# A change to a kernel

A Trainium2 kernel in raw Bass. Each change is traced through the code before it is run; then its result is given, and at the end why.

## The inputs

From the reference program:

~~~python
D_MODEL = 1024
BATCH = 1
SEQ = 256
DEPTH = 2
DEC_BATCH = 8
DEC_SEQ = 8
PAST_LEN = 2048
PAGE_SIZE = 128
GM_WIDTH = 1024
GM_GROUPS = 4
GM_GROUP_DIM = GM_WIDTH // GM_GROUPS
GM_CHUNK = 128
HG_HEADS = 8
HG_DK = 128
HG_DV = 128
HG_WIDTH = HG_HEADS * HG_DK
HG_CHUNK = 64
D_FF = 2816
N_EXPERTS = 8
TOP_K = 2
D_FF_EXPERT = 2816
N_DENSE = (DEPTH + 1) // 2
N_MOE = DEPTH // 2
IN_COLS = 2 * GM_WIDTH + 4 * HG_WIDTH + 2 * D_MODEL
EPS = 1e-6
kernel_name = "hybrid_gmlp_hgrn2_decoder_step"
_drawn_inputs = setup_inputs
def setup_inputs(seed: int = 0) -> dict:
    key = jax.random.key(seed)
    ks = jax.random.split(key, 40)
    nrm = lambda k, shape, s: jax.random.normal(k, shape, jnp.float32) * s
    d = D_MODEL
    return {
        "x_prompt": nrm(ks[0], (BATCH, SEQ, d), 1.0),
        "x_sample": nrm(ks[1], (DEC_BATCH, DEC_SEQ, d), 1.0),
        "c_prompt": nrm(ks[2], (BATCH, d), 1.0),
        "c_sample": nrm(ks[3], (DEC_BATCH, d), 1.0),
        "state_hgrn": nrm(ks[4], (DEPTH, DEC_BATCH, HG_HEADS, HG_DK, HG_DV), 0.5),
        "w_in": nrm(ks[5], (DEPTH, d, IN_COLS), d ** -0.5),
        "gm_ln_w": 1.0 + nrm(ks[6], (DEPTH, GM_WIDTH), 0.02),
        "gm_ln_b": nrm(ks[7], (DEPTH, GM_WIDTH), 0.02),
        "gm_ws": nrm(ks[8], (DEPTH, GM_GROUPS, GM_CHUNK, GM_CHUNK), GM_CHUNK ** -0.5),
        "gm_bs": 1.0 + nrm(ks[9], (DEPTH, GM_GROUPS, GM_CHUNK), 0.02),
        "hg_lb_raw": nrm(ks[10], (DEPTH, HG_WIDTH), 0.5),
        "hg_norm_w": 1.0 + nrm(ks[11], (DEPTH, HG_DV), 0.02),
        "w_branch_a": nrm(ks[12], (DEPTH, GM_WIDTH, d), GM_WIDTH ** -0.5),
        "w_branch_b": nrm(ks[13], (DEPTH, HG_WIDTH, d), HG_WIDTH ** -0.5),
        "w_out": nrm(ks[14], (DEPTH, d, d), d ** -0.5),
        "w_ada": nrm(ks[15], (DEPTH, d, 6 * d), 0.5 * d ** -0.5),
        "b_ada": nrm(ks[16], (DEPTH, 6 * d), 0.02),
        "norm_pre_mix": 1.0 + nrm(ks[17], (DEPTH, d), 0.02),
        "norm_post_mix": 1.0 + nrm(ks[18], (DEPTH, d), 0.02),
        "norm_pre_ffn": 1.0 + nrm(ks[19], (DEPTH, d), 0.02),
        "norm_post_ffn": 1.0 + nrm(ks[20], (DEPTH, d), 0.02),
        "w_ffn_gate": nrm(ks[21], (N_DENSE, d, D_FF), d ** -0.5),
        "w_ffn_up": nrm(ks[22], (N_DENSE, d, D_FF), d ** -0.5),
        "w_ffn_down": nrm(ks[23], (N_DENSE, D_FF, d), D_FF ** -0.5),
        "w_router": nrm(ks[24], (N_MOE, d, N_EXPERTS), d ** -0.5),
        "b_router": nrm(ks[25], (N_MOE, N_EXPERTS), 0.01),
        "w_exp_gate": nrm(ks[26], (N_MOE, N_EXPERTS, d, D_FF_EXPERT), d ** -0.5),
        "w_exp_up": nrm(ks[27], (N_MOE, N_EXPERTS, d, D_FF_EXPERT), d ** -0.5),
        "w_exp_down": nrm(ks[28], (N_MOE, N_EXPERTS, D_FF_EXPERT, d), D_FF_EXPERT ** -0.5),
    }
def setup_inputs(seed=0):
    import zlib
    import numpy as np
    out = dict(_drawn_inputs(seed))
    spreads = {}
    factors = {'gm_ln_w': 7.736,
     'gm_ln_b': 8.885,
     'gm_bs': 10.394,
     'hg_norm_w': 3.793,
     'norm_post_mix': 2.731,
     'norm_post_ffn': 3.095,
     'b_router': 2.852}
    for name, (base, spread) in spreads.items():
        noise = np.random.default_rng([zlib.crc32(name.encode()), seed]).standard_normal(out[name].shape)
        drawn = base * np.exp(spread * noise) if base else spread * noise
        out[name] = __import__('jax').numpy.asarray(drawn.astype(out[name].dtype))
    for name, factor in factors.items():
        out[name] = (out[name] * factor).astype(out[name].dtype)
    return out
~~~

## The kernel

This version passes the check below. Parts that the changes do not touch are left out, as marked.

~~~python
from contextlib import ExitStack
import numpy as np
import concourse.bass as bass
from concourse import mybir
F32 = mybir.dt.float32
F32R = mybir.dt.float32r
I32 = mybir.dt.int32
U8 = mybir.dt.uint8
U32 = mybir.dt.uint32
ALU = mybir.AluOpType
ACT = mybir.ActivationFunctionType
AX = mybir.AxisListType
P = 128
D = 1024
KD = D // P
TP = 256
NS, LS = 8, 8
TS = NS * LS
T = TP + TS
SEQS = 1 + NS
# ... lines 21 to 26 left out
DEPTH = 2
EPS = 1e-6
CW = 256
LEVELS = [1, 2, 4, 8, 16, 32, 64]
ADA_TILES = 6 * KD
EXTRA = 4
JOBS = NE + EXTRA
GROUPS = [(0, 512), (1024, 512), (2048, 384)]
# ... lines 35 to 38 left out
def side_units():
# ... lines 40 to 45 left out
    plan, number = {}, 0
# ... lines 47 to 58 left out
def tile_at(t):
    c0, w = GROUPS[t // 2]
# ... lines 61 to 64 left out
RIDES = {("ga", 0): [(0, "o", 0), (9, "norm", 0)],
# ... lines 66 to 70 left out
         ("gb", 2): [(0, "read", 6), (4, "read", 7), (10, "step", 12), (12, "step", 13)],
         ("gb", 3): [(1, "norm", 4), (6, "step", 14), (10, "step", 15)]}
# ... lines 73 to 76 left out
BASE = {}
GU_BASE, DOWN_BASE = 44, 66
for _l in range(DEPTH):
    for _n, _p in enumerate(PARTS):
        BASE[_l, _p] = _l * 70 + 4 * _n
CHUNKS = 70 + 44
ADA_FIRST = 2 * KD
ADA_N = 10
# ... lines 85 to 114 stand in the diff
    return n - min(max(n - DIRECT.start, 0), len(DIRECT))
def unit_columns(n):
    kind, what = UNITS[n]
    return 2 * CW if kind == "weight" and DOWN_BASE <= what[0] < DOWN_BASE + 4 and what[1] == 5 else UW
C_ID, C_IOTA, C_TRI, C_UPPER, C_SEQ, C_IOTA8, C_N = 0, 128, 256, 384, 512, 520, 528
def constants():
    c = np.zeros((P, C_N), np.float32)
    i = np.arange(P)
    c[:, C_ID:C_ID + P] = np.eye(P)
# ... lines 124 to 134 left out
class Seen:
    def __init__(self, eng):
        self.eng, self.n = eng, {}
    def next(self, sem):
        self.n[id(sem)] = self.n.get(id(sem), 0) + 1
        self.eng.wait_ge(sem, self.n[id(sem)])
# ... lines 141 to 144 left out
    def step(self, ins, sem):
        ins.then_inc(sem, 1)
        self.next(sem)
def build(nc, a, out):
    ctx = ExitStack()
    with ctx:
        sems = {}
        def sem(name):
            if name not in sems:
                sems[name] = ctx.enter_context(nc.semaphore(name))
            return sems[name]
        low = (nc.sbuf_base + 31) // 32 * 32
        def at(name, shape, dt, offset):
            return nc.alloc_sbuf_tensor_at(name, shape, dt, offset=low + offset, align_bytes=16)
        RING = 0
        O_X = 73728
        O_H1 = O_X + 10240
        HLB = 4 * (KD * T + 64)
        O_H2 = O_H1 + 2 * HLB
        O_F = O_H2 + 2 * HLB
        O_Q = O_F + 12288
        O_K = O_Q + 10240
        O_I = O_K + 10240
        O_V = O_I + 12288
# ... lines 169 to 189 left out
        GB = at("gb", [P, KD, T], F32, O_H2 + HLB)
        FG = at("fg", [P, HEADS, T], F32, O_F)
        KTM = at("ktm", [P, TT, D], F32, O_F)
        OT = at("ot", [P, 512], F32, O_F)
        OSQ = at("osq", [P, 512], F32, O_F + 2048)
        OS = at("os", [P, HEADS, TS], F32, O_F + 4096)
# ... lines 196 to 199 left out
        STB = at("stb", [P, 2, HEADS, P], F32, O_H2)
        IT = at("it", [P, TT, D], F32, O_I)
        VT = at("vt", [P, TT, D], F32, O_V)
# ... lines 203 to 209 stand in the diff
        IM = at("im", [P, 3, 512], F32, RING + 67584)
        PRH = at("prh", [P, KF, T], F32R, O_F)
        PRL = at("prl", [P, KF, T], F32R, O_F + 4 * KF * T)
        XTM = at("xtm", [P, TT, D], F32, O_I)
        CT = at("ct", [SEQS, D], F32, O_Q)
        VR = at("vr", [P, 2, P], F32, O_K)
        HMH = at("hmh", [P, TT, D], F32R, O_H1)
        HML = at("hml", [P, TT, D], F32R, O_H1 + 12288)
        XEH = at("xeh", [P, KD, P], F32R, O_H1 + 24576)
        XEL = at("xel", [P, KD, P], F32R, O_H1 + 28672)
        HT2 = at("ht2", [P, KD, T], F32, O_I)
        GTH = at("gth", [P, KF, P], F32R, O_I)
        GTL = at("gtl", [P, KF, P], F32R, O_I + 11264)
# ... lines 223 to 249 left out
        XI = at("xi", [1, 8], I32, R0 + 1824)
# ... lines 251 to 258 stand in the diff
        VEC = at("vec", [P, 2, P], F32, o + 7104)
        CS = at("cs", [P, KD, 2, ADA_N], F32R, O_M + 18656)
        RST = at("rst", [P, 512], F32, o + 8416)
        RSTD = at("rstd", [P, 512], F32, o + 10464)
        AM = at("am", [P, KD, SEQS], F32, o + 12512)
# ... lines 264 to 273 left out
        PS = ctx.enter_context(nc.psum_tensor("ps", [P, 8, 512], F32))
# ... lines 275 to 280 left out
        ada_src = [a["w_ada"][l].rearrange("(k p) n -> p k n", p=P) for l in range(DEPTH)]
# ... lines 282 to 284 left out
        raw_in = [sem(f"raw_in{n}") for n in range(RAW_UNITS)]
        hi_made, lo_made = sem("hi_made"), sem("lo_made")
        unit_used = sem("unit_used")
        psum_out = sem("psum_out")
        ada_made, rows_out, turned = sem("ada_made"), sem("rows_out"), sem("turned")
        aux_in, aux_out = sem("aux_in"), sem("aux_out")
# ... lines 291 to 302 left out
        def hm_unit(t, k, number):
            n = P if k < 4 else TS
            return t[0:n, k // 2, 512 * (k % 2):512 * (k % 2) + 512], PS[0:n, 4 + number % 2, :]
# ... lines 306 to 309 left out
        def state(s):
# ... lines 311 to 320 stand in the diff
                    q, part = what
                    l, c0 = 2 * q // ADA_TILES, 2 * q % ADA_TILES * P
                    src = ada_src[l][:, 4 * part:4 * part + 4, c0:c0 + CW]
                else:
                    c, part = what
                    if GU_BASE <= c < DOWN_BASE:
                        i, j = (c - GU_BASE) // 2, (c - GU_BASE) % 2
                        src = (gate_src, up_src)[j][:, 4 * part:4 * part + 4, i * CW:(i + 1) * CW]
                    elif DOWN_BASE <= c < DOWN_BASE + 4:
                        k = c - DOWN_BASE
                        src = down_src[:, 4 * part:min(4 * part + 4, KF), k * CW:(k + 1) * CW]
                    else:
                        l = 0 if c < GU_BASE else 1
                        p, k = PARTS[(c - 70 * l) // 4], c % 70 % 4 if l == 0 else (c - 70) % 4
                        w, c0 = wide[l, p]
                        src = w[:, 4 * part:4 * part + 4, c0 + k * CW:c0 + (k + 1) * CW]
                if n >= RAW_UNITS - 1:
# ... lines 338 to 345 stand in the diff
                u = wu[bass.ds(e, 1)].rearrange("e (k p) n -> p (e k) n", p=P)
                d = wd[bass.ds(e, 1)].rearrange("e (k p) n -> p (e k) n", p=P)
                for n in range(PAIRS):
                    if not (first and n < RAW_RING - 1):
                        sp.wait_ge(m_used, job * PAIRS + (n - RAW_RING + 2))
                    for j in range(2):
                        if n < GPAIRS:
                            (c0, w), k = GROUPS[n // KD], n % KD
                            src = (g, u)[j][:, k:k + 1, c0:c0 + 2 * w]
# ... lines 355 to 357 left out
                        sp.dma_start(MRAW[:, n % RAW_RING, 2 * w * j:2 * w * (j + 1)].unsqueeze(1),
                                     src).then_inc(m_raw[n % RAW_RING], 16)
            sp.wait_ge(unit_used, len(UNITS))
            sp.wait_ge(psum_out, CHUNKS)
# ... lines 362 to 364 left out
            sp.wait_ge(sem("routed"), 1)
# ... lines 366 to 370 left out
            for n in range(HI_RING):
                sp.wait_ge(m_used, extra * PAIRS + (NE * PAIRS + n - RAW_RING + 2))
                for j in range(2):
                    sp.dma_start(MRAW[:, n, D * j:D * (j + 1)], wg[0, 0:P, 0:D]).then_inc(m_raw[n], 16)
        @block.vector
        def _(dve):
# ... lines 377 to 379 left out
            def lo_until(n):
                while made_lo[0] < min(n, len(UNITS)):
# ... lines 382 to 388 left out
                    if u == DIRECT.stop:
                        dve.wait_ge(unit_used, u)
                    V.tensor_tensor(WLO[:, (u - 1) % RAW_UNITS, 0:w], RAW[:, u % RAW_UNITS, 0:w],
                                    WHI[:, u % HI_UNITS, 0:w].bitcast(F32), ALU.subtract).then_inc(lo_made, 1)
                    made_lo[0] += 1
            def modulation(q, n, src):
                V.tensor_tensor(MOD[:, 2 * q:2 * q + 2 * n, :], src,
                                VEC[:, 0, 2 * q:2 * q + 2 * n].unsqueeze(2).broadcast_to([P, 2 * n, SEQS]), ALU.add)\
                    .then_inc(ada_made, n)
            def turned_out(at_):
# ... lines 399 to 404 stand in the diff
            x = [0]
            def aux():
                see.next(aux_in)
# ... lines 408 to 414 left out
            def stats_dve(n, size, tiles):
# ... lines 416 to 418 left out
                see.next(std_made)
                st(V.reciprocal(RSTD[:, 0:n], RST[:, 0:n]))
            def seq(m):
                return m[:, :, 1:SEQS].unsqueeze(3).broadcast_to([P, m.shape[1], NS, LS])
# ... lines 423 to 426 left out
            def pre_norm_dve(l, w, sh, sc, parts, with_stats=True, lows=None):
                if with_stats:
                    dve.wait_ge(x_ready, see.n[id(x_ready)])
                dve.wait_ge(ada_made, (sc + KD) // 2)
                st(V.scalar_tensor_tensor(AM[:, :, :], MOD[:, sc:sc + KD, :], 1.0,
# ... lines 432 to 437 stand in the diff
                    if lows is not None:
                        lo_until(lows)
                    stats_dve(T, D, KD)
                def half(h):
# ... lines 442 to 445 left out
                def low_samples(h):
                    ks = slice(4 * h, 4 * h + 4)
                    see.next(sem("h_hi"))
                    V.tensor_tensor(v3(parts[1])[:, ks, TP:T], ht[:, ks, TP:T],
                                    v3(parts[0])[:, ks, TP:T].bitcast(F32), ALU.subtract)
                def low(d):
                    dve.wait_ge(sem("xr_made"), made[d])
                    see.next(sem("h_hi"))
# ... lines 454 to 471 left out
            def gate_dve(l, w, g):
                dve.wait_ge(ada_made, (g + KD) // 2)
# ... lines 474 to 503 left out
            see.step(V.tensor_copy(CSF[:, :, :], cs), sem("csf_made"))
            see.step(V.memset(CS[:, :, :, SEQS:ADA_N].bitcast(F32), 0.0), sem("cs_made"))
            see.step(V.tensor_copy(CS[:, :, 0, 0:SEQS], cs), sem("cs_made"))
            V.tensor_tensor(CS[:, :, 1, 0:SEQS], cs, CS[:, :, 0, 0:SEQS].bitcast(F32), ALU.subtract).then_inc(aux_out, 1)
# ... lines 508 to 528 left out
            def first_modulation(i):
# ... lines 530 to 532 left out
                dve.wait_ge(ada_made, i + 1)
# ... lines 534 to 549 left out
            for i in range(4):
# ... lines 551 to 554 left out
                see.next(sem("h_hi"))
                V.tensor_tensor(v3(H1L)[:, ks, TP:T], HT[:, ks, TP:T], v3(H1H)[:, ks, TP:T].bitcast(F32), ALU.subtract)
                for d in range(2 * i, 2 * i + 2):
                    see.next(sem("h_hi"))
                    V.scalar_tensor_tensor(v3(H1L)[:, d, 0:TP], HT[:, d, 0:TP], MOD[:, d, 0:1],
                                           v3(H1H)[:, d, 0:TP].bitcast(F32), ALU.add, ALU.subtract).then_inc(operand, 1)
                if i >= 2:
                    lo_until(ADA_FIRST + i - 1)
            see.next(sem("lb_exp"))
# ... lines 564 to 569 left out
            lo_until(ADA_FIRST + HI_UNITS)
            for l in range(DEPTH):
                if l:
                    pre_norm_dve(l, 0, ADA_TILES * l, ADA_TILES * l + 8, (H1H, H1L), with_stats=(l > 0),
# ... lines 574 to 579 stand in the diff
                    ins = V.tensor_scalar(KK[:, h, :], KK[:, h, :], OML[:, l, h:h + 1], None, ALU.mult)
                ins.then_inc(sem("k_ready"), 1)
                see.next(sem("k_ready"))
# ... lines 583 to 599 left out
                def level(n):
# ... lines 601 to 630 left out
                    see.next(sem("level_made"))
                dve.wait_ge(psum_out, BASE[l, "q"] + 4)
                see.next(sem("sc_zero"))
# ... lines 634 to 652 left out
                for k in range(4):
# ... lines 654 to 665 left out
                    if k == 1:
                        see.next(sem("vstd_made"))
# ... lines 668 to 684 left out
                for k in range(4):
                    c = BASE[l, "u"] + k
                    dve.wait_ge(psum_out, c + 1)
                    if k:
                        see.next(sem("a_lo"))
                    see.next(sem("mixed"))
                    see.step(V.tensor_tensor(T2[:, :, :], T1[:, 0], PS[:, 4:6, 0:T], ALU.mult), sem("a_made"))
                    see.next(sem("a_hi"))
# ... lines 693 to 699 left out
                see.next(sem("a_lo"))
# ... lines 701 to 734 left out
                def o_norm(dst, src, g):
                    stats_dve(512, P, 1)
                    st(V.tensor_tensor(dst, src, RSTD[:, :].rearrange("p (h t) -> p h t", h=dst.shape[1]), ALU.mult))
                    see.step(V.scalar_tensor_tensor(dst, dst, VEC[:, 1, 80 + l:81 + l], g, ALU.mult, ALU.mult),
                             sem("on_made"))
# ... lines 740 to 784 left out
                for d in range(0, KD, 2):
                    see.next(sem("h_hi"))
# ... lines 787 to 789 left out
                for k in range(4):
# ... lines 791 to 794 left out
                    dve.wait_ge(unit_used, ENDS[c])
# ... lines 796 to 800 left out
                    see.next(sem("merged_hi"))
# ... lines 802 to 806 left out
                gate_dve(l, 16, ADA_TILES * l + 16)
# ... lines 808 to 812 left out
                pre_norm_dve(l, 32, ADA_TILES * l + 24, ADA_TILES * l + 32, (H1H, H1L) if l == 0 else None,
                             lows=ENDS[BASE[l, "O"] + 3] + HI_UNITS - 1)
                after(BASE[l, "O"] + 3)
                if l == 0:
                    states_stored(dve, 0)
# ... lines 818 to 823 stand in the diff
                        V.tensor_tensor(T2[:, :, :], T1[:, 0], T1[:, 1], ALU.mult).then_inc(sem("ffn_prod"), 1)
# ... lines 825 to 828 left out
                    gate_dve(l, 48, ADA_TILES * l + 40)
                    for k in range(4):
# ... lines 831 to 837 stand in the diff
                    post_norm_dve(c)
# ... lines 839 to 846 left out
            def choose(job):
                for t in range(TT):
                    V.tensor_scalar(PM[:, t, :], CF[:, C_IOTA:C_IOTA + P], POSJ[:, t, bass.ds(job, 1)], None,
# ... lines 850 to 852 left out
            def hm_low(i):
                aux()
                dst, src = hm_unit(HML, HM_ORDER[i], x[0] - 1)
                see.next(sem("hm_hi"))
# ... lines 857 to 864 left out
            see.next(sem("lg_in"))
# ... lines 866 to 883 left out
            see.next(sem("top_exp"))
# ... lines 885 to 890 left out
            see.next(sem("pos_in"))
# ... lines 892 to 897 left out
            V.tensor_copy(WJ[:, :, 0:NE], WT[:, :, :])
# ... lines 899 to 904 stand in the diff
            V.memset(SW[:, :], 0.0).then_inc(y_made, 1)
            def tables(part):
# ... lines 907 to 910 left out
                else:
                    st(V.tensor_copy(XF[:, 4:5], CNT[:, 5, NE - 1:NE]))
                    V.tensor_copy(XI[0:1, 0:5], XF[0:1, 0:5]).then_inc(sem("routed"), 1)
                    see.next(sem("routed"))
# ... lines 915 to 1007 left out
        def _(act):
# ... lines 1009 to 1011 left out
            def hi_until(n):
                while made_hi[0] < min(n, len(UNITS)):
                    u, w = made_hi[0], unit_columns(made_hi[0])
                    act.wait_ge(raw_in[u % RAW_UNITS], 16 * (u // RAW_UNITS + 1))
# ... lines 1016 to 1018 left out
                    if u >= HI_UNITS:
                        act.wait_ge(unit_used, DIRECT.start if 0 <= u - DIRECT.stop < HI_UNITS else u - HI_UNITS + 1)
                    A.activation(WHI[:, u % HI_UNITS, 0:w], RAW[:, u % RAW_UNITS, 0:w], ACT.Copy).then_inc(hi_made, 1)
                    made_hi[0] += 1
            def rows_done(at_):
                if at_ in ROWS_AT:
                    q = ROWS_AT[at_]
                    act.wait_ge(unit_used, ROWS_UNIT[q] + 2)
# ... lines 1027 to 1034 stand in the diff
                    act.wait_ge(sq_used, nsq[0] - 3)
                A.activation(square_slot(nsq[0]), src, ACT.Square).then_inc(sq_made, 1)
                nsq[0] += 1
            def root(n):
                see.next(ms_made)
                A.activation(RST[:, 0:n], RST[:, 0:n], ACT.Sqrt).then_inc(std_made, 1)
            def out_chunk(c, k):
                j = k % 2
                if k == 3:
                    A.activation(ROOT1[:, :], ONES[:, 0:1], ACT.Sqrt)
                act.wait_ge(unit_used, ENDS[c])
                for m in range(2):
                    square(PS[:, 2 * j + m, 0:T])
                if k < 3:
                    A.activation(SA[:, 2 * k:2 * k + 2, :], PS[:, 2 * j:2 * j + 2, 0:T], ACT.Copy).then_inc(psum_out, 1)
                else:
                    see.next(sem("gate_made"))
                    root(T)
                    for m in range(2):
                        A.activation(SA[:, 2 * k + m, 0:TP], PS[:, 2 * j + m, 0:TP], ACT.Copy,
                                     scale=AM[:, 2 * k + m, 0:1])
# ... lines 1056 to 1067 stand in the diff
                        see.next(sem("hs_made"))
                        A.activation(v3(parts)[:, d:d + 4, TP:T], HT[:, d:d + 4, TP:T], ACT.Copy)\
                            .then_inc(sem("h_hi"), 1)
                    see.next(sem("xr_made"))
                    if parts is None:
                        A.activation(HT2[:, d, 0:TP], HT2[:, d, 0:TP], ACT.Identity, bias=MOD[:, sh + d, 0:1])\
                            .then_inc(sem("hp_made"), 1)
                    else:
                        A.activation(v3(parts)[:, d, 0:TP], HT[:, d, 0:TP], ACT.Identity, bias=MOD[:, sh + d, 0:1])\
# ... lines 1077 to 1080 left out
            act.dma_start(CT[1:SEQS, :], a["c_sample"]).then_inc(sem("c_in"), 16)
# ... lines 1082 to 1086 left out
            def rows_copy(i):
                act.wait_ge(unit_used, 2 * i + 2)
                src, dst = (slice(0, SEQS),) * 2 if 2 * i in DIRECT else (slice(0, 2 * ADA_N), slice(64, 64 + 2 * ADA_N))
                A.activation(ROWS0[dst, i * CW:(i + 1) * CW], PS[src, i % 4, 0:CW], ACT.Copy).then_inc(rows_out, 1)
# ... lines 1091 to 1102 left out
            see.next(sem("lb_shifted"))
# ... lines 1104 to 1106 left out
            for i in range(4):
                if i < 3:
                    rows_copy(5 + i)
                if i >= 2:
                    hi_until(ADA_FIRST + i - 1)
                see.next(sem("hs_made"))
                A.activation(v3(H1H)[:, 2 * i:2 * i + 2, TP:T], HT[:, 2 * i:2 * i + 2, TP:T], ACT.Copy)\
                    .then_inc(sem("h_hi"), 1)
                for d in range(2 * i, 2 * i + 2):
                    see.next(sem("xr_made"))
                    A.activation(v3(H1H)[:, d, 0:TP], HT[:, d, 0:TP], ACT.Identity, bias=MOD[:, d, 0:1])\
                        .then_inc(sem("h_hi"), 1)
            hi_until(ADA_FIRST + HI_UNITS)
# ... lines 1120 to 1125 stand in the diff
                    def one(c, j, n):
                        act.wait_ge(unit_used, ENDS[c])
# ... lines 1128 to 1130 left out
                def gates(c, j, n):
                    act.wait_ge(unit_used, ENDS[c])
# ... lines 1133 to 1135 left out
                def token_major(dst, func):
                    def one(c, j, n):
                        hi_until(PLACE[c, 0] + 1 + HI_UNITS)
                        act.wait_ge(unit_used, ENDS[c])
                        s = slice(n * CW, (n + 1) * CW)
                        A.activation(dst[:, 0:2, s], PS[:, 2 * j, :].rearrange("p (t n) -> p t n", t=2), func)
                        A.activation(dst[0:TS, 2, s], PS[0:TS, 2 * j + 1, 0:CW], func).then_inc(psum_out, 1)
# ... lines 1143 to 1147 left out
                for k in range(4):
                    c = BASE[l, "i"] + k
                    token_major(IT, ACT.Copy)(c, k % 2, k)
                    if k == 0:
                        see.next(sem("var_made"))
                        A.activation(MV[:, :, 2:3], MV[:, :, 2:3], ACT.Sqrt).then_inc(sem("vstd_made"), 1)
                for k in range(4):
                    c, j = BASE[l, "u"] + k, k % 2
                    act.wait_ge(unit_used, ENDS[c])
# ... lines 1157 to 1161 left out
                    A.activation(v3(H2H)[:, 2 * k:2 * k + 2, :], T2[:, :, :], ACT.Copy).then_inc(sem("a_hi"), 1)
# ... lines 1163 to 1170 left out
                def alone(n):
                    if n >= 3:
                        act.wait_ge(aux_out, mark["st", l, n - 3])
                    A.activation(IM[:, n % 3, :], IT[:, 2, 512 * (n % 2):512 * (n % 2) + 512], ACT.Copy,
                                 scale=CF[:, C_SEQ + n // 2:C_SEQ + n // 2 + 1]).then_inc(sem("im_made"), 1)
                act.wait_ge(sem("it_zero"), l + 1)
                for k in range(4):
# ... lines 1178 to 1184 left out
                    act.wait_ge(unit_used, ENDS[c])
# ... lines 1186 to 1188 left out
                for k in range(4):
# ... lines 1190 to 1197 left out
                    act.wait_ge(unit_used, ENDS[c])
                    if k == 3:
                        act.wait_ge(sem("on_made"), 5 * l + 5)
                        for d in range(0, KD, 2):
                            A.activation(v3(H1H)[:, d:d + 2, :], HT[:, d:d + 2, :], ACT.Copy).then_inc(sem("h_hi"), 1)
# ... lines 1203 to 1206 left out
                for k in range(4):
# ... lines 1208 to 1211 left out
                    A.activation(v3(H2H)[:, 2 * k:2 * k + 2, :], SA[:, 2 * k:2 * k + 2, :],
                                 ACT.Copy).then_inc(sem("merged_hi"), 1)
                    if k == 3:
                        hi_next(c)
                for k in range(4):
                    out_chunk(BASE[l, "O"] + k, k)
# ... lines 1218 to 1223 stand in the diff
                            c = GU_BASE + 2 * i + j
                            act.wait_ge(unit_used, ENDS[c])
                            if i:
                                act.wait_ge(sem("ffn_prod"), i)
                            A.activation(T1[:, j], banks(j), (ACT.Silu, ACT.Copy)[j]).then_inc(psum_out, 1)
                            hi_next(c)
                        act.wait_ge(sem("ffn_prod"), i + 1)
                        A.activation(PRH[:, 2 * i:2 * i + 2, :], T2[:, :, :], ACT.Copy).then_inc(sem("ffn_hi"), 1)
                    for k in range(4):
# ... lines 1233 to 1239 stand in the diff
            def hm_high(i):
                act.wait_ge(aux_in, mark["hm"] + i + 1)
                A.activation(*hm_unit(HMH, HM_ORDER[i], mark["hm"] + i), ACT.Copy).then_inc(sem("hm_hi"), 1)
            def m_hi_part(job, n):
# ... lines 1244 to 1247 left out
                A.activation(MHI[:, n % HI_RING, 0:w], MRAW[:, n % RAW_RING, 0:w], ACT.Copy).then_inc(m_hi, 1)
            def gathered(k, number):
                act.wait_ge(xe_in, number + 1)
                A.activation((XEH, XEL)[k // 2][:, 4 * (k % 2):4 * (k % 2) + 4, :],
# ... lines 1252 to 1257 stand in the diff
            A.activation(PR[:, :, 0:1], PR[:, :, 0:1], ACT.Exp).then_inc(sem("top_exp"), 1)
# ... lines 1259 to 1264 left out
            def job_act(job):
                A.activation(SPARE[:, 0:1], ONES[:, 0:1], ACT.Silu)
# ... lines 1267 to 1299 left out
            for t in range(TT):
                n = P if t < 2 else TS
                act.wait_ge(sem("y_in"), t + 1)
                A.activation(XTM[0:n, t, 0:512], PS[0:n, (0, 1, 3)[t], :], ACT.Copy).then_inc(sem("y_out"), 1)
        @block.gpsimd
        def _(pool):
            see = Seen(pool)
            small = sem("small_in")
            pool.dma_start(CF[:, :], a["const_f"]).then_inc(small, 16)
            vec = sem("vec_in")
            pool.dma_start(VR[0:96, 0, :], a["b_ada"].rearrange("l (j p) -> (l j) p", p=P)).then_inc(vec, 16)
            for n, k in enumerate(("norm_pre_mix", "norm_post_mix", "norm_pre_ffn", "norm_post_ffn", "hg_lb_raw")):
# ... lines 1312 to 1314 left out
            pool.memset(ONES[:, :], 1.0).then_inc(sem("ones_set"), 1)
# ... lines 1316 to 1319 left out
            pool.tensor_copy(CM[:, :, :], SC[:, 0:8 * P].rearrange("p (l t) -> p l t", l=8)).then_inc(sem("mask_made"), 1)
# ... lines 1321 to 1327 stand in the diff
                pool.dma_start(LNB[:, :], a["gm_ln_b"][l:l + 1, :].broadcast_to([P, D])).then_inc(sem("ln_in"), 16)
                pool.dma_start(WSR[:, :, :], a["gm_ws"][l].rearrange("g t s -> t g s")).then_inc(ws_in, 16)
                see.next(sem("wsrs_zero"))
# ... lines 1331 to 1343 left out
                see.next(sem("v_ready"))
# ... lines 1345 to 1347 left out
                def load_state(s):
                    t, place = state(s)
                    if s < 2:
                        pool.wait_ge(unit_used, ENDS[BASE[l, "A"] + 3])
# ... lines 1352 to 1360 left out
                pool.dma_start(out["sp"][l, 0].rearrange("h k v -> k h v"), ST[:, 1]).then_inc(sem("sp_stored"), 16)
# ... lines 1362 to 1370 left out
            pool.wait_ge(unit_used, len(UNITS))
# ... lines 1372 to 1386 left out
        def _(pe):
# ... lines 1388 to 1395 left out
            def stat(first, last, n=T, src=None):
# ... lines 1397 to 1402 left out
                M.matmul(PS[:, 6, 0:n], ONES[:, :], square_slot(counts["sq"] - 1) if src is None else src,
                         start=first, stop=last).then_inc(sq_used, 1)
# ... lines 1405 to 1407 left out
            def rows(q, bank):
                for part in range(2):
# ... lines 1410 to 1417 left out
                    ins.then_inc(unit_used, 1)
            def turn(src, c0, n):
# ... lines 1420 to 1423 left out
                ins.then_inc(turned, 1)
            def modulation(c, part):
                if (c, part) in ROWS_AT:
                    q = ROWS_AT[c, part]
                    pe.wait_ge(ada_made, q)
                    rows(q, 7)
                if (c, part) in TURN_AT:
                    pe.wait_ge(rows_out, TURN_AT[c, part] + 1)
                    turn(ROWS, 256, 2)
# ... lines 1433 to 1437 left out
            def unit(c, part):
                u = PLACE[c, part]
                pe.wait_ge(hi_made, split_units(u) + 1)
# ... lines 1441 to 1450 stand in the diff
                        if part and middle is not None:
                            middle()
                        w = unit(c, part)
                        for slot in range(8 * part, 8 * part + 8):
                            m, k = order[slot]
                            s = slice(k % 4 * CW + m * P, k % 4 * CW + (m + 1) * P)
                            t = slice(k * T, (k + 1) * T)
                            if need is not None:
                                need(k)
                            high_products(PS[:, 2 * j + m, 0:T], w[0][:, s], (parts[0][:, t], parts[1][:, t]), k == 0)
                            if side is not None:
# ... lines 1462 to 1467 left out
                        ins.then_inc(unit_used, 1)
# ... lines 1469 to 1472 left out
            def tokens(parts, l):
                def one(c, j, n):
                    def place(t):
                        return PS[:, 2 * j + t // 2, CW * (t % 2):CW * (t % 2) + CW]
                    for part in range(2):
# ... lines 1478 to 1491 left out
                        ins.then_inc(unit_used, 1)
# ... lines 1493 to 1495 left out
            def first_rows(i):
# ... lines 1497 to 1499 left out
                for part in range(2):
                    u = 2 * i + part
                    pe.wait_ge(raw_in[u % RAW_UNITS], 16 * (u // RAW_UNITS + 1))
# ... lines 1503 to 1506 left out
                    ins.then_inc(unit_used, 1)
            def first_turn(i):
                pe.wait_ge(rows_out, i + 1)
                if i >= 2:
                    pe.wait_ge(ada_made, i - 1)
# ... lines 1512 to 1519 left out
                ins.then_inc(turned, 1)
# ... lines 1521 to 1543 left out
            M.transpose(PS[:, b, P:P + 82], VR[0:82, 1, :], CF[0:82, C_ID:C_ID + 82]).then_inc(aux_in, 1)
# ... lines 1545 to 1558 left out
            for l in range(DEPTH):
                if l == 0:
                    pe.wait_ge(sem("tail_set"), 2)
                for k in range(4):
# ... lines 1563 to 1568 stand in the diff
                chunks(BASE[l, "q"], 4, channels(H1, l))
# ... lines 1570 to 1709 left out
                for k in range(4):
                    c = BASE[l, "O"] + k
                    if k == 0:
                        channels(H2, l, lambda d: pe.wait_ge(sem("merged_lo"), 4 * l + d // 2 + 1), ENDS_LAST)(
                            c, 0, k)
# ... lines 1715 to 1728 stand in the diff
                        for part in range(6):
                            w = unit(c, part)
# ... lines 1731 to 1733 left out
                            for kf in kfs:
                                if k == 0 and kf % 2 == 0:
                                    pe.wait_ge(sem("ffn_lo"), kf // 2 + 1)
                                for m in range(2):
                                    s = slice(kf % 4 * CW + m * P, kf % 4 * CW + (m + 1) * P)
# ... lines 1739 to 1741 left out
                            for kf in kfs:
                                for m in range(2):
                                    s = slice(kf % 4 * CW + m * P, kf % 4 * CW + (m + 1) * P)
                                    ins = M.matmul(PS[:, 2 * (k % 2) + m, 0:T], w[1][:, s], PRH[:, kf, :],
                                                   start=False, stop=(kf == KF - 1), skip_group_check=True)
# ... lines 1747 to 1755 stand in the diff
                for d in range(4):
                    ins = M.transpose(PS[0:n, b, d * P:(d + 1) * P], HT2[:, 4 * (k % 2) + d, t0:t0 + n], ident)
                ins.then_inc(aux_in, 1)
            pe.wait_ge(sem("hs_made"), mark["hs"])
            hm(0)
            hm(1)
            pe.wait_ge(sem("hp_made"), 4)
# ... lines 1763 to 1770 left out
                                   start=(k == 0), stop=(k == KD - 1))
# ... lines 1772 to 1777 stand in the diff
                for e in range(min(t, TT)):
                    ins = M.matmul(o_, ONES[:, :], SEL[:, e, :], start=(e == 0), stop=(t == TT and e == TT - 1))
                if t < TT:
                    ins = M.matmul(o_, CF[:, C_TRI:C_TRI + P], SEL[:, t, :], start=(t == 0), stop=True)
# ... lines 1782 to 1791 left out
            def combine(d, bank):
                o_, s = PS[:, bank, 0:T], slice(d * P, (d + 1) * P)
                M.matmul(o_, YEH[:, s], PTS[:, :], start=True, stop=False)
# ... lines 1795 to 1800 stand in the diff
                def pair(p):
# ... lines 1802 to 1919 left out
~~~

## The check

Each version is built for the chip and then run in the instruction-level simulator with its race detector on. The run must end, and the outputs must be finite and agree with the reference within bounds. A version can fail by a data race, a semaphore race, a deadlock, NaN or inf, wrong values, a read of memory that it has not written, or a refusal by the build. The simulator fills memory that was never written with NaN and refuses most reads of bytes that still belong to an earlier tile.

## Change 1, to the kernel above

~~~diff
--- before.py
+++ after.py
@@ -85,30 +85,27 @@
 UW = 4 * CW
 RAW_UNITS, HI_UNITS = 9, 5
 FIRST_PAIRS = (4, 5, 6, 7, 0, 1, 2, 3)
+PAIR_CHUNKS = (1, 3, 5, 7, 13, 15, 21, 23, 25, 27, 37, 39, 47, 49, 51, 53, 55, 57, 59, 61, 73, 75, 77, 91, 93, 95, 97, 107)
+PAUSE_PAIRS = (20, 32, 44)
 DIRECT = range(8, 16)
 def weight_units():
     units, places, ends, rows, rows_at, turn_at = [], {}, {}, {}, {}, {}
-    def modulation(at_=None):
-        q = len(rows)
+    def modulation(q):
         rows[q] = len(units)
         units.extend([("ada", (FIRST_PAIRS[q] if q < KD else q, part)) for part in range(2)])
-        if at_ is not None:
-            rows_at[at_] = q
-    for _ in range(ADA_FIRST // 2):
-        modulation()
+    for q in range(ADA_FIRST // 2):
+        modulation(q)
+    left = [q for q in range(KD, ADA_TILES) if not any(g <= q < g + 4 for g in PAUSE_PAIRS)]
     for c in range(CHUNKS):
         down = DOWN_BASE <= c < DOWN_BASE + 4
         for part in range(6 if down else 2):
             places[c, part] = len(units)
             units.append(("weight", (c, part)))
             ends[c] = len(units)
-            if down and part in (1, 3) and len(rows) < ADA_TILES:
-                modulation((c, part))
-                turn_at[c, part + 1 + part // 3] = len(rows) - 1
-        if c < DOWN_BASE and c % 2:
-            modulation((c, 1))
-            turn_at[c + 1, 1 if c + 1 < DOWN_BASE else 0] = len(rows) - 1
-    assert len(rows) == ADA_TILES
+        if c in PAIR_CHUNKS:
+            rows_at[c, 1], turn_at[c + 1, 1] = left[0], left[0]
+            modulation(left.pop(0))
+    assert not left
     return units, places, ends, rows, rows_at, turn_at
 UNITS, PLACE, ENDS, ROWS_UNIT, ROWS_AT, TURN_AT = weight_units()
 def split_units(n):
@@ -203,7 +200,10 @@
         GS = at("gs", [P, KD, T], F32, O_V)
         ROWS = at("rows", [P, CW], F32, O_V + 11264)
         ROWS0 = at("rows0", [P, 8 * CW], F32, O_V)
-        CSF = at("csf", [P, KD, SEQS], F32, O_F)
+        ROWSP = at("rowsp", [P, 4 * CW], F32, O_V)
+        PAUSE_O = [[O_I, O_I + 4096, O_I + 8192, O_V, O_F, O_F + 4096, O_F + 8192, O_V + 4096],
+                   [O_H1, O_H1 + 4096, O_H1 + HLB, O_H1 + HLB + 4096, O_H2, O_H2 + 4096, O_H2 + HLB, O_H2 + HLB + 4096]]
+        PAUSE = [[at(f"pause{s}_{n}", [P, UW], F32, at_) for n, at_ in enumerate(PAUSE_O[s])] for s in range(2)]
         SA = at("sa", [P, KD, T], F32, O_A)
         BA = at("ba", [P, 1280], F32, O_A)
         BB = at("bb", [P, 640], F32, O_A + 5120)
@@ -251,8 +251,9 @@
         XF = at("xf", [P, 8], F32, R0 + 1856)
         o = O_M
         CF = at("cf", [P, C_N], F32, o)
-        SUM = at("sum", [P, ADA_N], F32, o + 8128)
-        ROOT1 = at("root1", [P, 1], F32, o + 8192)
+        CSF = at("csf", [P, KD, SEQS], F32, o + 7952)
+        SUM = at("sum", [P, ADA_N], F32, o + 8240)
+        ROOT1 = at("root1", [P, 1], F32, o + 8288)
         CM = at("cm", [P, 8, P], U8, o + 2112)
         ONES = at("ones", [P, P], F32, o + 3136)
         MOD = at("mod", [P, 2 * ADA_TILES, SEQS], F32, o + 3648)
@@ -311,10 +312,17 @@
             return (STB[:, s % 2] if s % 4 < 2 else ST[:, 1 - s % 2], s % 4)
         def square_slot(n):
             return T1[:, n % 4 // 2, n % 2, :]
+        def pause_bank(s, half):
+            return 4 if half == 0 else (5, 5, 7)[s]
         mark = {}
         block = ctx.enter_context(nc.Block())
         @block.sync
         def _(sp):
+            def load_pause(s, n):
+                q = PAUSE_PAIRS[s] + n // 2
+                l, c0 = 2 * q // ADA_TILES, 2 * q % ADA_TILES * P
+                sp.dma_start(PAUSE[s % 2][n][:, :].rearrange("p (k n) -> p k n", k=4),
+                             ada_src[l][:, 4 * (n % 2):4 * (n % 2) + 4, c0:c0 + CW]).then_inc(sem(f"pause_in{n // 4}"), 16)
             def load_unit(n):
                 kind, what = UNITS[n]
                 if kind == "ada":
@@ -338,8 +346,15 @@
                     sp.wait_ge(unit_used, n - RAW_UNITS + 2)
                 sp.dma_start(RAW[:, n % RAW_UNITS, 0:unit_columns(n)].rearrange("p (k n) -> p k n", k=src.shape[1]),
                              src).then_inc(raw_in[n % RAW_UNITS], 16)
+            last = (ENDS[BASE[0, "gb"] + 3], ENDS[DOWN_BASE - 1], ENDS[BASE[1, "gb"] + 3])
             for n in range(len(UNITS)):
                 load_unit(n)
+                for s in range(3):
+                    first = last[s] + RAW_UNITS - 2
+                    if n == first and s != 1:
+                        sp.wait_ge(sem("on_made"), 5 * (s // 2) + 5)
+                    if first <= n < first + 8:
+                        load_pause(s, n - first)
             wg, wu, wd = (a[k][0] for k in ("w_exp_gate", "w_exp_up", "w_exp_down"))
             def load_job(job, e, first=False):
                 g = wg[bass.ds(e, 1)].rearrange("e (k p) n -> p (e k) n", p=P)
@@ -399,6 +414,9 @@
                 if at_ in TURN_AT:
                     see.next(turned)
                     modulation(TURN_AT[at_], 1, PS[:, 7, 256:288].rearrange("p (t n) -> p t n", t=2)[:, :, 0:SEQS])
+            def pause_turned(s):
+                see.next(turned)
+                modulation(PAUSE_PAIRS[s], 4, PS[:, 7, 256:384].rearrange("p (t n) -> p t n", t=8)[:, :, 0:SEQS])
             def after(c):
                 lo_until(ENDS[c] + HI_UNITS)
                 turned_out((c, 1))
@@ -432,6 +450,8 @@
                                           VEC[:, 1, w + 8 * l:w + 8 * l + 8].unsqueeze(2).broadcast_to([P, KD, SEQS]),
                                           ALU.add, ALU.mult))
                 ht = HT2 if parts is None else HT
+                if parts is None:
+                    dve.wait_ge(sem("pause_made"), 5)
                 st(V.tensor_tensor(samples(ht), samples(X), seq(AM), ALU.mult))
                 rb = RSTD[:, 0:T]
                 if with_stats:
@@ -574,6 +594,8 @@
                                  lows=ENDS[DOWN_BASE + 3] + HI_UNITS if l else None)
                 for k in range(4):
                     after(BASE[l, "f"] + k)
+                    if l and k == 0:
+                        pause_turned(1)
                 dve.wait_ge(psum_out, BASE[l, "f"] + 4)
                 for h in range(HEADS):
                     V.tensor_scalar(FG[:, h, :], FG[:, h, :], OML[:, l, h:h + 1], LB[:, l, h:h + 1], ALU.mult, ALU.add)
@@ -818,6 +840,8 @@
                     for i in range(11):
                         for j in range(2):
                             after(GU_BASE + 2 * i + j)
+                            if i + j == 0:
+                                pause_turned(0)
                         dve.wait_ge(psum_out, GU_BASE + 2 * i + 2)
                         if i:
                             dve.wait_ge(sem("ffn_lo"), i)
@@ -831,7 +855,6 @@
                         c = DOWN_BASE + k
                         for part in range(6):
                             lo_until(PLACE[c, part] + HI_UNITS)
-                            turned_out((c, part))
                         if k < 3:
                             lo_until(ENDS[c] + HI_UNITS)
                             gated_chunk(c, k)
@@ -899,6 +922,7 @@
             V.memset(POSJ[:, :, JOBS:], -1.0)
             st(V.memset(WJ[:, :, JOBS:], 0.0))
             choose(0)
+            pause_turned(2)
             m_lo_part(0, 2)
             m_lo_part(0, 3)
             dve.wait_ge(m_aux_out, 2)
@@ -1027,8 +1051,7 @@
                     A.activation(ROWS[64:64 + 2 * ADA_N, :], PS[0:2 * ADA_N, 7, 0:CW], ACT.Copy).then_inc(rows_out, 1)
             def hi_next(c):
                 hi_until(ENDS[c] + HI_UNITS)
-                if c < DOWN_BASE:
-                    rows_done((c, 1))
+                rows_done((c, 1))
             nsq = [0]
             def square(src):
                 if nsq[0] >= 4:
@@ -1056,12 +1079,17 @@
                     A.activation(SA[:, 2 * k:2 * k + 2, TP:T], PS[:, 2 * j:2 * j + 2, TP:T], ACT.Copy)\
                         .then_inc(psum_out, 1)
                 hi_next(c)
+            def pause_rows(s, half):
+                act.wait_ge(sem("pause_made"), 2 * s + half + 1)
+                A.activation(ROWSP[0:SEQS, 512 * half:512 * half + 512], PS[0:SEQS, pause_bank(s, half), :], ACT.Copy)\
+                    .then_inc(rows_out, 2)
             def square_x(number):
                 for d in range(KD):
                     if number:
                         act.wait_ge(x_ready, KD * (number - 1) + d + 1)
                     square(X[:, d, :])
                 root(T)
+                pause_rows(number - 1, 0)
             def pre_norm_act(l, sh, parts):
                 for d in range(KD):
                     if parts is not None and d % 4 == 0:
@@ -1120,6 +1148,7 @@
             for l in range(DEPTH):
                 if l:
                     pre_norm_act(l, ADA_TILES * l, H1H)
+                    pause_rows(1, 1)
                 def banks(j):
                     return PS[:, 2 * j:2 * j + 2, 0:T]
                 def plain(dst, func, scale=1.0):
@@ -1218,6 +1247,7 @@
                 square_x(2 * l + 1)
                 pre_norm_act(l, ADA_TILES * l + 24, H1H if l == 0 else None)
                 if l == 0:
+                    pause_rows(0, 1)
                     states_stored(act, 0)
                     for i in range(11):
                         for j in range(2):
@@ -1233,7 +1263,6 @@
                         c = DOWN_BASE + k
                         for part in range(6):
                             hi_until(PLACE[c, part] + HI_UNITS)
-                            rows_done((c, part))
                         out_chunk(c, k)
                     square_x(2)
             states_stored(act, 1)
@@ -1252,6 +1281,7 @@
                              PS[:, GATHER_BANKS[k], :].rearrange("p (k n) -> p k n", k=4), ACT.Copy).then_inc(xe_out, 1)
             for i in range(4):
                 hm_high(i)
+            pause_rows(2, 1)
             m_hi_part(0, 0)
             m_hi_part(0, 1)
             see.next(sem("top_made"))
@@ -1321,7 +1351,7 @@
             see.next(sem("mask_made"))
             for l in range(DEPTH):
                 if l:
-                    pool.wait_ge(unit_used, ENDS[GU_BASE - 1])
+                    pool.wait_ge(unit_used, ENDS[DOWN_BASE + 3] + 1)
                 ws_in, bs_in = sem("ws_in"), sem("bs_in")
                 pool.memset(WSRS[:, :, :], 0.0).then_inc(sem("wsrs_zero"), 1)
                 pool.dma_start(LNW[:, :], a["gm_ln_w"][l:l + 1, :].broadcast_to([P, D])).then_inc(sem("ln_in"), 16)
@@ -1441,10 +1471,22 @@
                 if part == 0 and c >= 2:
                     pe.wait_ge(psum_out, c - 1)
                 return WHI[:, u % HI_UNITS, :], WLO[:, (u - 1) % RAW_UNITS, :]
-            def keep_busy(n):
+            def pause(s, half):
                 pe.wait_ge(aux_out, x[0])
-                for _ in range(n):
-                    M.matmul(PS[:, 5, 0:T], ONES[:, :], CF[:, 0:T], start=True, stop=True)
+                pe.wait_ge(ada_made, PAUSE_PAIRS[s])
+                pe.wait_ge(sem(f"pause_in{half}"), 64 * (s + 1))
+                for i in range(2):
+                    for k in range(KD):
+                        ins = M.matmul(PS[0:SEQS, pause_bank(s, half), i * CW:(i + 1) * CW], CSF[:, k, :],
+                                       PAUSE[s % 2][4 * half + 2 * i + k // 4][:, k % 4 * CW:(k % 4 + 1) * CW],
+                                       start=(k == 0), stop=(k == KD - 1))
+                ins.then_inc(sem("pause_made"), 1)
+            def pause_turn(s):
+                pe.wait_ge(rows_out, PAUSE_PAIRS[s] + 4)
+                for t in range(8):
+                    ins = M.transpose(PS[:, 7, 256 + 16 * t:256 + 16 * t + SEQS], ROWSP[0:SEQS, t * P:(t + 1) * P],
+                                      CF[0:SEQS, C_ID:C_ID + SEQS])
+                ins.then_inc(turned, 1)
             def channels(parts, l, need=None, order=BY_M, side=None, middle=None, end=None):
                 def one(c, j, n):
                     for part in range(2):
@@ -1563,6 +1605,8 @@
                     c = BASE[l, "f"] + k
                     if k == 0:
                         channels(H1, l, lambda d: pe.wait_ge(operand, n_operand + d + 1), BY_K)(c, k % 2, k)
+                        if l:
+                            pause_turn(1)
                     else:
                         channels(H1, l)(c, k % 2, k)
                 n_operand += KD
@@ -1715,14 +1759,16 @@
                     else:
                         channels(H2, l, middle=lambda: stats(range(2 * k - 2, 2 * k)),
                                  end=(lambda: stats(range(KD - 2, KD))) if k == 3 else None)(c, k % 2, k)
-                keep_busy(7)
+                pause(2 * l, 0)
                 stats()
-                keep_busy(8)
+                pause(2 * l, 1)
                 if l == 0:
                     for i in range(11):
                         for j in range(2):
                             need = None if i + j else lambda d: pe.wait_ge(operand, n_operand + d + 1)
                             channels(H1, l, need, BY_M if i + j else BY_K)(GU_BASE + 2 * i + j, j, None)
+                            if i + j == 0:
+                                pause_turn(0)
                     n_operand += KD
                     for k in range(4):
                         c = DOWN_BASE + k
@@ -1747,9 +1793,9 @@
                             ins.then_inc(unit_used, 1)
                             modulation(c, part)
                     stats(range(KD - 2, KD))
-                    keep_busy(7)
+                    pause(1, 0)
                     stats()
-                    keep_busy(8)
+                    pause(1, 1)
             def hm(i):
                 k, b = HM_ORDER[i], aux()
                 n, t0 = (P if k < 4 else TS), P * (k // 2)
@@ -1772,6 +1818,7 @@
             ins.then_inc(sem("lg_in"), 1)
             hm(4)
             hm(5)
+            pause_turn(2)
             pe.wait_ge(sem("sel_made"), 1)
             for t in range(TT + 1):
                 o_ = PS[:, 1, 8 * t:8 * t + 8]
@@ -1795,6 +1842,8 @@
                 return M.matmul(o_, YEL[:, s], PTS[:, :], start=False, stop=True)
             pe.wait_ge(p_made, 1)
             for k in range(4):
+                if k == 3:
+                    pe.wait_ge(ada_made, ADA_TILES)
                 gather(k)
             def job_pe(job):
                 pe.wait_ge(xe_out, job * 4 + 4)
~~~

### Trace

1. Hunks in order.
 - `PAIR_CHUNKS` and `PAUSE_PAIRS` replace the alternating placement of modulation pairs.
 - New tiles `ROWSP` and `PAUSE`; `CSF` moves to `o + 7952`, `SUM` to `o + 8240`, `ROOT1` to `o + 8288`.
 - `pause_bank`: bank 4 for half 0, bank 5, 5 or 7 for half 1.
 - SP: `load_pause` with `pause_in0` and `pause_in1`, two `on_made` waits.
 - DVE: `pause_turned`, a `pause_made` wait of 5 before `HT2`, `turned_out` removed from the down chunks.
 - ACT: `pause_rows` in `square_x`, after three pre-norms or hm steps; `rows_done` in `hi_next`.
 - Pool: the layer-1 wait becomes `ENDS[DOWN_BASE + 3] + 1`.
 - PE: `pause`, `pause_turn`, `keep_busy` removed, `ada_made` wait before gather 3.

2. Does the pair list balance? `ADA_TILES` is 48 and the first loop takes 0..7. `left` is 40 minus 12, so 28. `PAIR_CHUNKS` has 4+2+4+2+8+3+4+1 = 28 entries. Chunks up to 39 take pairs 8..19, chunks 47..61 take 24..31, chunks 73..107 take 36..43. The pauses fill 20..23, 32..35 and 44..47 between them. The final assertion holds.

3. Do the counters keep step? Each ordinary pair adds 1 to `rows_out` and `ada_made`. A pause adds 2+2 to `rows_out` and 4 to `ada_made`. `pause(0)` waits for `ada_made` 20, `pause_turn(0)` for `rows_out` 24, then pair 24 waits for 24. The last is 44 then 48. Consumers: layer-0 pre-FFN needs (32+8)/2 = 20, its gate 24, layer-1 pre-mix 32, its gate 36, pre-FFN 44. Each is supplied in time.

4. Do loads match the products? `n = 4*half + 2*i + part` on SP, and PE reads `4*half + 2*i + k//4`. Four DMAs of 16 give 64 per pause on each half, and the waits are 64, 128, 192. Only the full total of one pause is waited for, and the previous pause was fully awaited before. The Trainium skill's page on DMA makes a full increment mean landed data. The indices agree: `ROWSP` column tile t is MOD tile `2q+t`.

5. Can the SP wait block PE? At `n = ENDS[gb3] + 7` all gb units and 8 more are already issued. `on_made` 5 comes from gb3's `norm` ride, so nothing later is needed. This closes. `load_unit(n)` waits `unit_used >= n - 7 = ENDS`, so for s=1 H1's gate/up reads by PE are over.

6. Does `ROWSP` overwrite live bytes? It covers `O_V..O_V+4096`, which is `PAUSE[0][3]`, a half-0 buffer. ACT writes only after `pause_made` says half 0 is finished. Half 1 uses `O_F` onward and `O_V + 4096`. For s=1 it lies on the tail of `PRL` (which ends at `O_V + 11264`, exactly where `ROWS` starts); `pause_made` 3 follows the down products on PE's ordered stream. For s=2, `GTH`/`GTL` reach `O_V + 10240`, and gather 3 waits for `ada_made` 48. Closed.

7. Are the s=1 inputs safe from the next pre-norm? Half 0 holds H1H and H1L; ACT writes H1H after `pause_rows(1, 0)`, and DVE writes H1L after `h_hi`. For s=2, `HT2` is 10240 bytes at `O_I`, inside buffers 0..2, half 0; DVE waits `pause_made` 5. Closed. Where `HT` lies is left out.

8. Small tiles: VEC spans 7104..8128 and CSF 7952..8240, an overlap of 176 bytes, VEC row 1 from column 84. The printed transposes fill row 1 only to column 81, and the largest printed index is `80 + l`. The DVE copy into VEC is left out, so no finding.

9. Matmul form: CSF is a [128, 9] fp32 stationary operand, the moving one is 256 columns, output 9 partitions of one bank. The second `start` in the bank clears bits of a finished group, not data. Legal.

10. Who reuses banks 4 and 5 after a pause? `pause` waits `aux_out >= x[0]`, so the earlier uses are consumed. It does not advance `x[0]`, so its own bank contents are invisible to `aux()`. For s=0 and s=1, `pause_turn` waits for both row copies shortly after, before the printed aux traffic resumes. Those close.

11. For s=2, what guards bank 4? After `pause(2, 1)` PE runs `pe.wait_ge(sem("hs_made"), mark["hs"])`, `hm(0)`, `hm(1)`. `hm_unit` names `PS[0:n, 4 + number % 2, :]`, so two consecutive numbers cover both 4 and 5. One of them writes bank 4. Half 1 went to bank 7, out of their way; half 0 did not.

12. Is ACT's read of bank 4 before that write? The read is in `square_x(3)`: `root(T)`, then `pause_rows(2, 0)`. `root` increments `std_made`, and only afterwards is the copy issued. DVE needs `std_made` and `pause_made` 5, neither of which follows the copy, then produces the normalised samples that PE's `hs_made` wait is for. ACT takes part in `hp_made`, but `pe.wait_ge(sem("hp_made"), 4)` stands after `hm(1)`. The copy's own increment, `rows_out`, is first awaited by PE in `pause_turn(2)`, after `hm(5)`.

13. Might `aux_out` supply the order? All previous aux increments were satisfied at `pause`, before the copy, so they cannot. The printed chain is `root` → `std_made` → DVE → `hs_made` → PE write of bank 4, with the ACT copy on a side branch. The Trainium skill's PSUM page warns that TensorE writing a bank that ScalarE reads in the same quadrant needs a semaphore. In time the copy probably finishes first, because DVE still has a reciprocal and several products to do, but nothing enforces it. Some DVE lines between are left out.

14. Weighing: counters, loads and buffer reuse hold. The pair `pause_rows(2, 0)` reading bank 4 and `hm(0)` or `hm(1)` writing it has no printed order, and a race detector that follows semaphores would be expected to report it. Remaining doubt lies in the omitted pre-norm lines. The forecast is a data race in PSUM bank 4.

Verdict before the run: it fails with a data race (chance of passing: 42 in 100).

### Result

The version failed with a data race.

~~~text
PsumBankConflict: PSUM bank conflict (core 0): PE WRITE(ps) and the earlier Activation READ(ps) both use PSUM bank 4, partitions 0-31, and nothing orders them: the earlier instruction is Activation instruction #678 and engine PE is only synchronized with Activation instructions through #677.
Prior Instruction I-6826 : ACT Activation out=[dt.float32@rowsp_84_set:[[1024, 9], [1, 512]]] in=[dt.float32@ps_set+2048:[[4096, 9], [1, 512]], 0, 1, 0] func=ActivationFunctionType.Copy  update:S[rows_out]+=2
Current Instruction I-16739 :  PE Matmult wait:S[aux_out]>=161 out=[dt.float32@ps_set+2048:[[4096, 64], [1, 128]]] in=[dt.float32@cf_144_set:[[528, 128], [1, 128]], dt.float32@ht2_114_set+1536:[[2560, 128], [1, 64]]] start_tensor_calc=True stop_tensor_calc=True is_transpose=True tile_size=(128, 64) tile_position=(0, 0) 
~~~

## Trying a fix

Steps 11 to 13 found this. Activation #678 is `pause_rows(2, 0)` reading bank 4; the PE transpose from `ht2` is the `hm` write, whose `aux_out` wait of 161 does not cover that read. PE needs `rows_out` at 44 + 2 before `hm(0)`; half 1 adds its 2 later.

~~~diff
--- before.py
+++ after.py
@@ -1804,4 +1804,5 @@
                 ins.then_inc(aux_in, 1)
             pe.wait_ge(sem("hs_made"), mark["hs"])
+            pe.wait_ge(rows_out, PAUSE_PAIRS[2] + 2)
             hm(0)
             hm(1)
~~~

`rows_out` reaches 46 only through the bank 4 copy, so both early `hm` writes follow it. No cycle arises: that copy needs only `root(T)` and `pause_made` 5, both supplied by earlier PE work, and half 1 is not awaited. For pauses 0 and 1, `pause_turn` already waits. A second fault may remain in left-out bank 7 users or in the VEC and CSF overlap, but printed lines favour passing. Chance of passing: 80 in 100.

The patched version passed the check.

The patched version passed, so the missing order was the fault the check found; it was not run on a chip. The patch cures it: PE's wait for 46 counts half 0's copy and leaves half 1 free. It also holds back `hm(0)` without need if that transpose writes bank 5; the lines that settle which of `hm(0)` and `hm(1)` writes bank 4 are left out. Calling `pause_rows(number - 1, 0)` before `root(T)` could give the same order through `std_made`, but was not run.

## Why change 1 failed

The deciding rule is in the message and in the Trainium skill's PSUM page: ScalarE reading while TensorE writes one bank and quadrant is a hardware error.

Before the change no printed ACT line read bank 4 between `root(T)` in `square_x(3)` and the `hm_high` calls, and `keep_busy` filled bank 5 with products that no printed line read.

The order is missing on a chip too: nothing there holds the PE write behind ACT's copy, so the two may meet in bank 4. Whether they do was not run.

The trace in hindsight. The forecast was right, and steps 11 to 13 decided it. Recounted, these hold: 28 entries in `PAIR_CHUNKS`, 28 pairs left, `rows_out` 24 at `pause_turn(0)`, and the 176-byte overlap of `VEC` and `CSF`. Step 8 rested on left-out lines, as did step 7 for the place of `HT` and step 13 for the DVE lines. The result settles step 13's doubt about a hidden order. The patched version passes with the same `CSF` overlap, so that overlap is not a fault the check finds. The trace named no second fault, and the run showed none.

To carry over. When a PSUM read is added after an instruction whose semaphore already releases later work, check that the next access by another engine to that bank and quadrant is ordered after the new read, by the read's own increment or a later one of its engine on a compute instruction or a drain, directly or through other engines. The earlier increment does not give that order.
